# Final output projection's last column group (split accumulation, earlier residual load), a filler matmul in the first norm, and a shifted modulation schedule

A Trainium2 kernel in Tile, reviewed for correctness before it was run.

## The reference

~~~python
import math
import jax, jax.numpy as jnp
from jax import lax
import numpy as np
D_MODEL = 2048
BATCH = 1
SEQ = 256
DEPTH = 2
GRID_W = 64
CTX_LEN = 256
N_MIXERS = 2
N_RET_LAYERS = (DEPTH + 1) // 2
N_ATTN_LAYERS = DEPTH // 2
RET_HEADS = 8
RET_DK = D_MODEL // RET_HEADS
RET_DV = 2 * RET_DK
RET_CHUNK = 128
RET_QK_W = RET_HEADS * RET_DK
RET_V_W = RET_HEADS * RET_DV
RET_IN = 2 * RET_QK_W + 2 * RET_V_W
ATTN_HEADS = 16
ATTN_KV_HEADS = 4
ATTN_HEAD_DIM = D_MODEL // ATTN_HEADS
ATTN_GROUP = ATTN_HEADS // ATTN_KV_HEADS
WINDOW = 128
ATTN_BLOCK = 128
ATTN_Q_W = ATTN_HEADS * ATTN_HEAD_DIM
ATTN_KV_W = ATTN_KV_HEADS * ATTN_HEAD_DIM
ATTN_IN = 2 * ATTN_Q_W + 2 * ATTN_KV_W
ROPE_BASE = 10000.0
EPS = 1e-6
NEG_INF = -1e30
kernel_name = 'hybrid_retention_swa_prefix_dit'
def _rms_norm(x, gain):
    xf = x.astype(jnp.float32)
    y = xf * lax.rsqrt(jnp.mean(xf * xf, axis=-1, keepdims=True) + EPS)
    return (y * gain.astype(jnp.float32)).astype(x.dtype)
def _rope_axis(x, pos):
    n2 = x.shape[-1] // 2
    inv = ROPE_BASE ** (-jnp.arange(n2, dtype=jnp.float32) / n2)
    ang = pos.astype(jnp.float32)[:, None] * inv[None, :]
    cos, sin = jnp.cos(ang), jnp.sin(ang)
    xf = x.astype(jnp.float32)
    x1, x2 = xf[..., :n2], xf[..., n2:]
    return jnp.concatenate([x1 * cos - x2 * sin, x1 * sin + x2 * cos], axis=-1).astype(x.dtype)
def _rope_2d(x, row, col):
    half = x.shape[-1] // 2
    return jnp.concatenate([_rope_axis(x[..., :half], row), _rope_axis(x[..., half:], col)], axis=-1)
def _heads(t, n, d):
    b, l, _ = t.shape
    return t.reshape(b, l, n, d).transpose(0, 2, 1, 3)
def _retention_chunked(q, k, v, log_gamma, s0, inclusive):
    b, h, l, dk = q.shape
    dv = v.shape[-1]
    n = l // RET_CHUNK
    qc = q.reshape(b, h, n, RET_CHUNK, dk)
    kc = k.reshape(b, h, n, RET_CHUNK, dk)
    vc = v.reshape(b, h, n, RET_CHUNK, dv)
    idx = jnp.arange(RET_CHUNK, dtype=jnp.float32)
    diff = idx[:, None] - idx[None, :]
    allowed = (diff >= 0) if inclusive else (diff > 0)
    lg = log_gamma[:, None, None]
    decay = jnp.where(allowed[None], jnp.exp(lg * jnp.maximum(diff, 0.0)[None]), 0.0)
    scores = jnp.einsum('bhnid,bhnjd->bhnij', qc, kc) * decay[None, :, None]
    inner = jnp.einsum('bhnij,bhnjv->bhniv', scores, vc)
    q_w = jnp.exp(log_gamma[:, None] * (idx + 1.0)[None])[None, :, None, :, None]
    k_w = jnp.exp(log_gamma[:, None] * (RET_CHUNK - 1.0 - idx)[None])[None, :, None, :, None]
    chunk_decay = jnp.exp(log_gamma * RET_CHUNK)[None, :, None, None]
    xs = (jnp.moveaxis(qc * q_w, 2, 0), jnp.moveaxis(kc * k_w, 2, 0), jnp.moveaxis(vc, 2, 0))
    def step(state, blk):
        qb, kb, vb = blk
        out = jnp.einsum('bhid,bhdv->bhiv', qb, state)
        state = chunk_decay * state + jnp.einsum('bhjd,bhjv->bhdv', kb, vb)
        return state, out
    s_fin, cross = lax.scan(step, s0, xs)
    out = inner + jnp.moveaxis(cross, 0, 2)
    return out.reshape(b, h, l, dv), s_fin
def _retention_bidir(q, k, v, lg_f, lg_b, s0_f, s0_b):
    o_f, s_f = _retention_chunked(q, k, v, lg_f, s0_f, True)
    flip = lambda t: jnp.flip(t, axis=2)
    o_b, s_b = _retention_chunked(flip(q), flip(k), flip(v), lg_b, s0_b, False)
    return o_f + flip(o_b), s_f, s_b
def _retention_mixer(h_lat, h_ctx, w_in, logit_f, logit_b, norm_gain, w_out, row, col, with_ctx_out):
    lg_f = jax.nn.log_sigmoid(logit_f.astype(jnp.float32))
    lg_b = jax.nn.log_sigmoid(logit_b.astype(jnp.float32))
    def project(h):
        p = h @ w_in
        q = _heads(p[..., :RET_QK_W], RET_HEADS, RET_DK).astype(jnp.float32) * (RET_DK ** -0.5)
        k = _heads(p[..., RET_QK_W:2 * RET_QK_W], RET_HEADS, RET_DK).astype(jnp.float32)
        v = _heads(p[..., 2 * RET_QK_W:2 * RET_QK_W + RET_V_W], RET_HEADS, RET_DV).astype(jnp.float32)
        g = p[..., 2 * RET_QK_W + RET_V_W:]
        return q, k, v, g
    def finish(o, g):
        b, h, l, dv = o.shape
        on = o * lax.rsqrt(jnp.mean(o * o, axis=-1, keepdims=True) + EPS)
        on = on.transpose(0, 2, 1, 3).reshape(b, l, h * dv) * norm_gain.astype(jnp.float32)
        return (on.astype(g.dtype) * jax.nn.silu(g)) @ w_out
    q_c, k_c, v_c, g_c = project(h_ctx)
    q_l, k_l, v_l, g_l = project(h_lat)
    q_l = _rope_2d(q_l, row, col)
    k_l = _rope_2d(k_l, row, col)
    b = h_lat.shape[0]
    zeros = jnp.zeros((b, RET_HEADS, RET_DK, RET_DV), jnp.float32)
    o_c, s_f, s_b = _retention_bidir(q_c, k_c, v_c, lg_f, lg_b, zeros, zeros)
    o_l, _, _ = _retention_bidir(q_l, k_l, v_l, lg_f, lg_b, s_f, s_b)
    y_l = finish(o_l.astype(jnp.float32), g_l).astype(h_lat.dtype)
    y_c = finish(o_c, g_c).astype(h_ctx.dtype) if with_ctx_out else None
    return y_l, y_c
def _attn_out(o, g, w_out):
    b, _, _, l, _ = o.shape
    o = o.transpose(0, 3, 1, 2, 4).reshape(b, l, ATTN_Q_W)
    return (o * jax.nn.silu(g)) @ w_out
def _attention_mixer(h_lat, h_ctx, w_in, q_gain, k_gain, sink, w_out, row, col, with_ctx_out):
    qd, kvd = ATTN_Q_W, ATTN_KV_W
    scale = ATTN_HEAD_DIM ** -0.5
    sink_g = sink.astype(jnp.float32).reshape(ATTN_KV_HEADS, ATTN_GROUP)
    p_l = h_lat @ w_in
    q_l = _rms_norm(_heads(p_l[..., :qd], ATTN_HEADS, ATTN_HEAD_DIM), q_gain)
    k_l = _rms_norm(_heads(p_l[..., qd:qd + kvd], ATTN_KV_HEADS, ATTN_HEAD_DIM), k_gain)
    v_l = _heads(p_l[..., qd + kvd:qd + 2 * kvd], ATTN_KV_HEADS, ATTN_HEAD_DIM)
    g_l = p_l[..., qd + 2 * kvd:]
    q_l = _rope_2d(q_l, row, col)
    k_l = _rope_2d(k_l, row, col)
    b, _, l, _ = q_l.shape
    q_l = q_l.reshape(b, ATTN_KV_HEADS, ATTN_GROUP, l, ATTN_HEAD_DIM)
    p_c = h_ctx @ (w_in if with_ctx_out else w_in[:, qd:qd + 2 * kvd])
    off = qd if with_ctx_out else 0
    k_c = _rms_norm(_heads(p_c[..., off:off + kvd], ATTN_KV_HEADS, ATTN_HEAD_DIM), k_gain)
    v_c = _heads(p_c[..., off + kvd:off + 2 * kvd], ATTN_KV_HEADS, ATTN_HEAD_DIM)
    n_ctx = k_c.shape[2]
    nb = l // ATTN_BLOCK
    qb = q_l.reshape(b, ATTN_KV_HEADS, ATTN_GROUP, nb, ATTN_BLOCK, ATTN_HEAD_DIM)
    def band(t):
        tp = jnp.pad(t, ((0, 0), (0, 0), (ATTN_BLOCK, ATTN_BLOCK), (0, 0)))
        tp = tp.reshape(b, ATTN_KV_HEADS, nb + 2, ATTN_BLOCK, ATTN_HEAD_DIM)
        return jnp.concatenate([tp[:, :, :-2], tp[:, :, 1:-1], tp[:, :, 2:]], axis=3)
    kb, vb = band(k_l), band(v_l)
    s_win = jnp.einsum('bkgnid,bknjd->bkgnij', qb, kb).astype(jnp.float32) * scale
    s_ctx = jnp.einsum('bkgnid,bkcd->bkgnic', qb, k_c).astype(jnp.float32) * scale
    i_idx = jnp.arange(ATTN_BLOCK)[None, :, None]
    j_idx = jnp.arange(3 * ATTN_BLOCK)[None, None, :]
    n_idx = jnp.arange(nb)[:, None, None]
    q_pos = n_idx * ATTN_BLOCK + i_idx
    k_pos = n_idx * ATTN_BLOCK - ATTN_BLOCK + j_idx
    valid = (jnp.abs(q_pos - k_pos) <= WINDOW) & (k_pos >= 0) & (k_pos < l)
    s_win = jnp.where(valid, s_win, NEG_INF)
    sink_col = jnp.broadcast_to(sink_g[None, :, :, None, None, None], s_win.shape[:-1] + (1,))
    probs = jax.nn.softmax(jnp.concatenate([s_win, s_ctx, sink_col], axis=-1), axis=-1)
    p_win = probs[..., :3 * ATTN_BLOCK].astype(vb.dtype)
    p_ctx = probs[..., 3 * ATTN_BLOCK:3 * ATTN_BLOCK + n_ctx].astype(v_c.dtype)
    o_l = (jnp.einsum('bkgnij,bknjd->bkgnid', p_win, vb)
           + jnp.einsum('bkgnic,bkcd->bkgnid', p_ctx, v_c))
    o_l = o_l.reshape(b, ATTN_KV_HEADS, ATTN_GROUP, l, ATTN_HEAD_DIM)
    y_l = _attn_out(o_l, g_l, w_out)
    y_c = None
    if with_ctx_out:
        q_c = _rms_norm(_heads(p_c[..., :qd], ATTN_HEADS, ATTN_HEAD_DIM), q_gain)
        q_c = q_c.reshape(b, ATTN_KV_HEADS, ATTN_GROUP, n_ctx, ATTN_HEAD_DIM)
        s_c = jnp.einsum('bkgid,bkcd->bkgic', q_c, k_c).astype(jnp.float32) * scale
        sink_c = jnp.broadcast_to(sink_g[None, :, :, None, None], s_c.shape[:-1] + (1,))
        p_c_attn = jax.nn.softmax(jnp.concatenate([s_c, sink_c], axis=-1), axis=-1)[..., :n_ctx]
        o_c = jnp.einsum('bkgic,bkcd->bkgid', p_c_attn.astype(v_c.dtype), v_c)
        y_c = _attn_out(o_c, p_c[..., qd + 2 * kvd:], w_out)
    return y_l, y_c
def setup_inputs(seed: int = 0) -> dict:
    key = jax.random.key(seed)
    ks = jax.random.split(key, 20)
    f32 = jnp.float32
    def nrm(k, shape, s):
        return jax.random.normal(k, shape, f32) * s
    e = 5.0 + jnp.arange(RET_HEADS, dtype=f32)
    gamma_logit = jnp.log1p(-jnp.exp2(-e)) + e * math.log(2.0)
    return {
        'x': nrm(ks[0], (BATCH, SEQ, D_MODEL), 1.0),
        'c': nrm(ks[1], (BATCH, D_MODEL), 1.0),
        'ctx': nrm(ks[2], (BATCH, CTX_LEN, D_MODEL), 1.0),
        'c_ctx': nrm(ks[3], (D_MODEL,), 1.0),
        'norm_gain': 1.0 + nrm(ks[4], (DEPTH, D_MODEL), 0.1),
        'ada_w': nrm(ks[5], (DEPTH, D_MODEL, 3 * D_MODEL), 0.5 * D_MODEL ** -0.5),
        'ada_b': nrm(ks[6], (DEPTH, 3 * D_MODEL), 0.01),
        'ret_w_in': nrm(ks[7], (N_RET_LAYERS, D_MODEL, RET_IN), D_MODEL ** -0.5),
        'ret_decay_logit_fwd': gamma_logit[None] + nrm(ks[8], (N_RET_LAYERS, RET_HEADS), 0.1),
        'ret_decay_logit_bwd': gamma_logit[None] + nrm(ks[9], (N_RET_LAYERS, RET_HEADS), 0.1),
        'ret_norm_gain': 1.0 + nrm(ks[10], (N_RET_LAYERS, RET_V_W), 0.1),
        'ret_w_out': nrm(ks[11], (N_RET_LAYERS, RET_V_W, D_MODEL), RET_V_W ** -0.5),
        'attn_w_in': nrm(ks[12], (N_ATTN_LAYERS, D_MODEL, ATTN_IN), D_MODEL ** -0.5),
        'attn_q_gain': 1.0 + nrm(ks[13], (N_ATTN_LAYERS, ATTN_HEAD_DIM), 0.1),
        'attn_k_gain': 1.0 + nrm(ks[14], (N_ATTN_LAYERS, ATTN_HEAD_DIM), 0.1),
        'attn_sink': nrm(ks[15], (N_ATTN_LAYERS, ATTN_HEADS), 0.5),
        'attn_w_out': nrm(ks[16], (N_ATTN_LAYERS, ATTN_Q_W, D_MODEL), ATTN_Q_W ** -0.5),
    }
def reference(x, c, ctx, c_ctx, norm_gain, ada_w, ada_b, ret_w_in, ret_decay_logit_fwd,
              ret_decay_logit_bwd, ret_norm_gain, ret_w_out, attn_w_in, attn_q_gain,
              attn_k_gain, attn_sink, attn_w_out):
    l = x.shape[1]
    rows = l // GRID_W
    row = jnp.repeat(jnp.arange(rows, dtype=jnp.int32), GRID_W)
    col = jnp.tile(jnp.arange(GRID_W, dtype=jnp.int32), rows)
    c_act = jax.nn.silu(c)
    cc_act = jax.nn.silu(c_ctx)
    for i in range(DEPTH):
        j = i // N_MIXERS
        with_ctx_out = i < DEPTH - 1
        mod_l = c_act @ ada_w[i] + ada_b[i]
        mod_c = cc_act @ ada_w[i] + ada_b[i]
        sh_l, sc_l, gt_l = jnp.split(mod_l, 3, axis=-1)
        sh_c, sc_c, gt_c = jnp.split(mod_c, 3, axis=-1)
        h_l = _rms_norm(x, norm_gain[i]) * (1 + sc_l[:, None]) + sh_l[:, None]
        h_c = _rms_norm(ctx, norm_gain[i]) * (1 + sc_c) + sh_c
        if i % N_MIXERS == 0:
            y_l, y_c = _retention_mixer(h_l, h_c, ret_w_in[j], ret_decay_logit_fwd[j],
                                        ret_decay_logit_bwd[j], ret_norm_gain[j], ret_w_out[j],
                                        row, col, with_ctx_out)
        else:
            y_l, y_c = _attention_mixer(h_l, h_c, attn_w_in[j], attn_q_gain[j], attn_k_gain[j],
                                        attn_sink[j], attn_w_out[j], row, col, with_ctx_out)
        x = x + gt_l[:, None] * y_l
        if with_ctx_out:
            ctx = ctx + gt_c * y_c
    return x
_drawn_inputs = setup_inputs
def setup_inputs(seed=0):
    import zlib
    import numpy as np
    out = dict(_drawn_inputs(seed))
    spreads = {}
    factors = {'ada_b': 5.403,
     'ret_norm_gain': 2.837,
     'attn_q_gain': 8.0,
     'attn_k_gain': 8.0,
     'attn_sink': 8.0}
    for name, (base, spread) in spreads.items():
        noise = np.random.default_rng([zlib.crc32(name.encode()), seed]).standard_normal(out[name].shape)
        drawn = base * np.exp(spread * noise) if base else spread * noise
        out[name] = __import__('jax').numpy.asarray(drawn.astype(out[name].dtype))
    for name, factor in factors.items():
        out[name] = (out[name] * factor).astype(out[name].dtype)
    return out
~~~

## The kernel before

This version passed the check below.

Parts that the change does not touch are left out, as marked.

~~~python
import math
from contextlib import ExitStack
from itertools import chain
import numpy as np
import concourse.bass as bass
import concourse.tile as tile
from concourse import mybir
from concourse.masks import make_identity
from concourse._compat import with_exitstack
F32 = mybir.dt.float32
F32R = mybir.dt.float32r
BF16 = mybir.dt.bfloat16
AF = mybir.ActivationFunctionType
ALU = mybir.AluOpType
AX = mybir.AxisListType
PSUM = bass.MemoryType.PSUM
DRAM = bass.MemoryType.DRAM
D = 2048
KB = 16
T = 512
L = 256
H = 8
EPS = 1e-6
LOG2E = 1.4426950408889634
GAP1, GAP2 = 5, 2
ORDER = "q0 g0 q1 g1 q2 g2 q3 g3".split()
PUMP = 2
VORDER = ("X0 Z0 X1 Z1 X2 Z2 X3 Z3", "Y0 Z0 Y1 Z1 Y2 Z2 Z3 Y3", "X0 Y0 X1 Y1 X2 Y2 X3 Y3", "Y0 Y1 Y2 Y3")
WIDE_ADA = "1Y0 1Z0 1Z1 2Y3 3Y0 3Y1".split()
WIDE_SUMS = "0Z2 0X3 0Z3 1Y0 1Z0 1Y1 1Z1 1Y2 2Y2 2X3 2Y3 3Y0".split()
ASCALE = 128.0 ** -0.5
C_EXPN = 0
C_MASK = C_EXPN + 64
C_END = C_MASK + 256
V_C = 0
V_NG = V_C + 32
V_AB = V_NG + 32
V_LGT = V_AB + 96
V_SEL = V_LGT + 16
V_RG = V_SEL + 2
V_SINK = V_RG + 32
V_QG = V_SINK + 16
V_KG = V_QG + 128
V_END = V_KG + 128
@with_exitstack
def backbone(ctx: ExitStack, tc, xT_d, w0_d, wo0_d, w1_d, wo1_d, adaS_d, adaB_d,
             vec_d, cst_d, ropeR_d, ropeA_d, out_d, dbg=None):
    nc = tc.nc
    P = 128
    const = ctx.enter_context(tc.tile_pool(name="const", bufs=1))
    strm = ctx.enter_context(tc.tile_pool(name="strm", bufs=1))
    r1 = ctx.enter_context(tc.tile_pool(name="r1", bufs=1))
    ps_acc = ctx.enter_context(tc.tile_pool(name="ps_acc", bufs=5, space=PSUM))
    ps_m = ctx.enter_context(tc.tile_pool(name="ps_m", bufs=3, space=PSUM))
    dram = ctx.enter_context(tc.tile_pool(name="dram", bufs=1, space=DRAM))
    def acc_tile():
        return ps_acc.tile([P, 512], F32, name="acc", tag="acc")
    def m_tile():
        return ps_m.tile([P, 512], F32, name="pm", tag="pm")
    vec = const.tile([P, V_END], F32, name="vec")
    nc.sync.dma_start(out=vec[:, :V_RG], in_=vec_d[:, :V_RG])
    cst = const.tile([P, C_END], F32, name="cst")
    ident = const.tile([P, P], F32, name="ident")
    make_identity(nc, ident)
    ones = const.tile([P, 1], F32, name="ones")
    nc.vector.memset(ones, 1.0)
    two = const.tile([P, 1], F32, name="two")
    nc.vector.memset(two, 2.0)
    sixt = const.tile([P, 1], F32, name="sixt")
    nc.vector.memset(sixt, 1.0 / 16)
    mhalf = const.tile([P, 1], F32, name="mhalf")
    nc.vector.memset(mhalf, -0.5)
    cact = const.tile([P, KB, 2], F32, name="cact")
    sh0 = const.tile([P, KB, 2], F32, name="sh0")
    gs0 = const.tile([P, KB, 2], F32, name="gs0")
    gt0 = const.tile([P, KB, 2], F32, name="gt0")
    sh1 = const.tile([P, KB, 2], F32, name="sh1")
    gs1 = const.tile([P, KB, 2], F32, name="gs1")
    gt1 = const.tile([P, KB, 2], F32, name="gt1")
    gam = const.tile([P, 8, 8], F32, name="gam")
    gam16 = const.tile([P, 8, 8], F32, name="gam16")
    lg2 = const.tile([P, 16], F32, name="lg2")
    pin_t = const.tile([P, 1], F32, name="pin_t")
# ... lines 84 to 86 left out
    hT_h = r1.tile([P, KB, T], F32R, name="hT_h")
    hl = [None] * 8
    def h_l(kb):
        return hl[kb // 2][:, kb % 2, :]
    def h1(kb, s):
        return (hT_h[:, kb, :] if s else h_l(kb)).rearrange("p (a t) -> p a t", a=2)
    def sub(out, a, hi):
        return nc.vector.tensor_tensor(out=out, in0=a, in1=hi.bitcast(F32), op=ALU.subtract)
    def comb(out, a, b, op):
        return nc.vector.tensor_tensor(out=out, in0=a, in1=b, op=op)
    def split(hi, lo, src):
        nc.scalar.copy(hi, src)
        return sub(lo, src, hi)
    def hold(*after):
        st = ExitStack()
        for i in after:
# ... lines 103 to 106 left out
    def load_raw(src):
        t = strm.tile([P, 2, 512], F32, name="wraw", tag="wraw", bufs=5)
# ... lines 109 to 112 left out
    def split_w(raw):
        wh = strm.tile([P, 2, 512], F32R, name="wh", tag="wh", bufs=3)
        wl = strm.tile([P, 2, 512], F32R, name="wl", tag="wl", bufs=3)
# ... lines 116 to 118 left out
        return wh, wl
    def mm3(ps, a, b, start, stop, skip=False):
        (ah, al), (bh, bl) = a, b
        nc.tensor.matmul(ps, lhsT=ah, rhs=bh, start=start, stop=False, skip_group_check=skip)
        nc.tensor.matmul(ps, lhsT=ah, rhs=bl, start=False, stop=False, skip_group_check=skip)
        return nc.tensor.matmul(ps, lhsT=al, rhs=bh, start=False, stop=stop, skip_group_check=skip).ins
    def gemm_ws(w_d, chunk, nkp, moving, n, hook=None, pre=None, tail=1, raws=(), first=0):
        accs = [acc_tile()[:, :n] for _ in range(4)]
        w = {}
        for kp in range(first, nkp):
            if pre is not None:
                pre(kp)
            w[kp] = split_w(raws[kp]) if kp < len(raws) else load_w(w_d[chunk, kp])
            if kp < nkp - tail:
                kps = [kp]
            elif kp < nkp - 1:
                if hook is not None:
                    hook()
                continue
            else:
                kps = range(nkp - tail, nkp)
            for j in range(4):
                for kb in [2 * k + k2 for k in kps for k2 in range(2)]:
                    wh, wl = w[kb // 2]
                    js = slice(j * P, (j + 1) * P)
                    mm3(accs[j], (wh[:, kb % 2, js], wl[:, kb % 2, js]), moving(kb),
                        start=(kb == 2 * first), stop=(kb == 2 * nkp - 1))
            if hook is not None:
                hook()
        return accs
    def gemm_ws2(w_d, chunk, nkp, s, hook=None, pre=None, tail=1):
        accs = [acc_tile() for _ in range(4)]
        w = {}
        for kp in range(nkp):
            if pre is not None:
                pre(kp)
            w[kp] = load_w(w_d[chunk, kp])
            if nkp - tail <= kp < nkp - 1:
                continue
            kps = [kp] if kp < nkp - 1 else list(range(nkp - tail, nkp))
            def passes(js_, lo):
                for j in js_:
                    js = slice(j * P, (j + 1) * P)
                    for kb in [2 * k + k2 for k in kps for k2 in range(2)]:
                        wk = w[kb // 2][lo][:, kb % 2, js]
                        if lo:
                            nc.tensor.matmul(accs[j][:, 0:L], lhsT=wk, rhs=h1(kb, s)[:, 0],
                                             start=False, stop=(kb == 2 * nkp - 1))
                        else:
                            nc.tensor.matmul(accs[j], lhsT=wk, rhs=h1(kb, s).rearrange("p a t -> p (a t)"),
                                             start=(kb == 0), stop=False)
            for js_ in ([range(4)] if kp < nkp - 1 else [[j] for j in range(4)]):
                for lo in range(2):
                    passes(js_, lo)
            if hook is not None:
                hook()
        return accs
    def gemm_ts(w_d, chunk, nkp, stat, ntok, hook=None, pre=None):
        accs = [acc_tile() for _ in range(ntok)]
        for kp in range(nkp):
            if pre is not None:
                pre(kp)
            wh, wl = load_w(w_d[chunk, kp])
            for t in range(ntok):
                for k2 in range(2):
                    kb = 2 * kp + k2
                    mm3(accs[t], stat(kb, t), (wh[:, k2, :], wl[:, k2, :]),
                        start=(kb == 0), stop=(kb == 2 * nkp - 1))
            if hook is not None:
                hook()
        return accs
    def h_mov(kb):
        return hT_h[:, kb, :], h_l(kb)
    def h_stat(kb, t):
        s = slice(t * P, (t + 1) * P)
        return hT_h[:, kb, s], h_l(kb)[:, s]
    def h1_stat(kb, t):
        s = slice(t % 2 * P, (t % 2 + 1) * P)
        h = h1(kb, t // 2)
        return h[:, 0, s], h[:, 1, s]
    def rms_scale(pool, ssq_ps, n, inv_n):
        ms = pool.tile([P, n], F32, name="ms", tag=f"ms{n}", bufs=3)
        if not isinstance(ssq_ps, list):
            ssq_ps = [ssq_ps]
        nc.vector.tensor_scalar(out=ms, in0=ssq_ps[0], scalar1=inv_n, scalar2=EPS,
                                op0=ALU.mult, op1=ALU.add)
        for s in ssq_ps[1:]:
            nc.vector.scalar_tensor_tensor(out=ms, in0=s, scalar=inv_n, in1=ms,
                                           op0=ALU.mult, op1=ALU.add)
        rs = pool.tile([P, n], F32, name="rs", tag=f"rs{n}", bufs=3)
        nc.gpsimd.tensor_tensor(out=rs, in0=ms, in1=mhalf.to_broadcast([P, n]), op=ALU.pow)
        return rs
    def rstd_columns(pool, parts, b0, b1, inv_n):
        n = b1 - b0
        sp = m_tile()
        for i, p in enumerate(parts):
            for t in range(n):
                nc.tensor.matmul(sp[:, n * i + t:n * i + t + 1], lhsT=p[:, (b0 + t) * P:(b0 + t + 1) * P],
                                 rhs=ones, start=True, stop=True)
        return rms_scale(pool, [sp[:, n * i:n * i + n] for i in range(len(parts))], n, inv_n)
    def rstd_rows(rs, bp, b0, b1):
        for t in range(b1 - b0):
            nc.tensor.transpose(bp[:, (b0 + t) * P:(b0 + t + 1) * P], rs[:, t:t + 1].to_broadcast([P, P]), ident)
        return bp
    def token_rstd(pool, parts, blocks=(0, 4), between=None):
        b0, b1 = blocks
        rs = rstd_columns(pool, parts, b0, b1, 1.0 / D)
        bp = m_tile()
        if between is not None:
            behind = between()
        with tc.issue_after(behind) if between is not None else ExitStack():
            return rstd_rows(rs, bp, b0, b1)
    def modulate(t, kb, sh, dst, kinds=(0, 1)):
        for s in kinds:
            c = slice(s * L, (s + 1) * L)
            hi, lo = dst(s)
            last_hi[0] = nc.scalar.activation(hi, t[:, c], AF.Identity, bias=sh[:, kb, s:s + 1]).ins
            last = nc.vector.scalar_tensor_tensor(out=lo, in0=t[:, c], scalar=sh[:, kb, s:s + 1],
                                                  in1=hi.bitcast(F32), op0=ALU.add, op1=ALU.subtract)
        return last.ins
    def scaled(t, src, kb, gs, rB, kinds=(0, 1)):
        for s in kinds:
            c = slice(s * L, (s + 1) * L)
            nc.vector.scalar_tensor_tensor(out=t[:, c], in0=src[:, c], scalar=gs[:, kb, s:s + 1],
                                           in1=rB[:, c], op0=ALU.mult, op1=ALU.mult)
# ... lines 244 to 256 left out
    uB_d = dram.tile([7, H, P, 2, L], F32, name="uB_d")
    wS_d = dram.tile([4, 4, 4, P, 4, 256], F32, name="wS_d")
    SUMS = (((1, 0), (1, 1)), ((1, 0), (0, 0)), ((0, 0), (0, 1)), ((0, 1), (1, 1)))
# ... lines 260 to 274 left out
    x1_d = dram.tile([KB, P, L], F32, name="x1_d")
    v_d = dram.tile([H, P, 4, 512], F32, name="v_d")
    qk_d = dram.tile([4, P, 4, 512], F32, name="qk_d")
    pow_d = dram.tile([H, 255], F32, name="pow_d")
    skew_d = dram.tile([H, P * 255], F32, name="skew_d")
    gamT_d = dram.tile([2, 4, H, P], F32, name="gamT_d")
    crow_d = dram.tile([2, D], F32, name="crow_d")
    adap_cm = tc.tile_pool(name="adapA", bufs=1, side="right")
    adap = [adap_cm.__enter__()]
    pb_cm = tc.tile_pool(name="pb", bufs=1, side="right")
    pb = pb_cm.__enter__()
    def wide(tag, name, bufs=1):
        return pb.tile([P, 512], F32, name=name, tag=tag, bufs=bufs)
    xl = vec[:, V_LGT:V_LGT + 16]
    def sm(nm):
        return pb.tile([P, 16], F32, name=nm, tag=nm)
# ... lines 291 to 319 left out
    with tc.tile_pool(name="pa", bufs=1) as pa:
        x01 = pa.tile([P, 2, T], F32, name="x01")
        xp = [x01] + [r1.tile([P, 2, T], F32, name="xp", tag=f"hl{k}") for k in range(1, 8)]
        ssq2 = strm.tile([P, 2, 512], F32, name="ssq2", tag="wl", bufs=3)
        ssq2e = strm.tile([P, 2, 512], F32, name="ssq2e", tag="wh", bufs=3)
        sqb = pa.tile([P, 2, 2, 512], F32, name="sqb", tag="sg")
        ssq = wide("rows", "ssq")
        cpad = wide("cpad", "cpad").rearrange("p (k t) -> p k t", t=32)
        nc.gpsimd.memset(cpad, 0.0)
        nc.scalar.activation(cact.rearrange("p k t -> p (k t)"), vec[:, V_C:V_C + 32], AF.Silu)
        nc.vector.tensor_copy(cpad[:, :, 0:2], cact)
        ab1 = const.tile([P, KB], F32, name="ab1")
        nc.vector.tensor_scalar(out=ab1, in0=ab[:, 0, 1, :], scalar1=1.0, scalar2=None, op0=ALU.add)
        e = decay_exp()
        pe = [None]
        def after():
            return tc.issue_after(pe[0]) if pe[0] is not None else ExitStack()
        warm = m_tile()
        def keep_warm(src, n=512, out=warm):
            with after():
                pe[0] = nc.tensor.matmul(out[:, :n], lhsT=ident, rhs=src[:, :n], start=True, stop=True).ins
        for i in range(9):
            k0, nk = (2 * i, 2) if i < 7 else (i + 7, 1)
            src = xp[k0 // 2][:, k0 % 2:k0 % 2 + nk, :]
            nc.sync.dma_start(out=src, in_=xT_d[:, k0:k0 + nk, :])
            sq = sqb[:, i % 2, :nk, :] if i < 7 else ssq2e[:, i - 7:i - 6, :]
            keep_warm(src[:, 0, :])
            if i == 0:
                nc.scalar.activation(ssq2, src, AF.Square)
                continue
            nc.scalar.activation(sq, src, AF.Square)
            if i < 7:
                nc.vector.tensor_tensor(out=ssq2, in0=ssq2, in1=sq, op=ALU.add)
        nc.vector.tensor_tensor(out=ssq, in0=ssq2[:, 0, :], in1=ssq2[:, 1, :], op=ALU.add)
        nc.vector.tensor_tensor(out=ssq, in0=ssq, in1=ssq2e[:, 0, :], op=ALU.add)
        adaS0 = adaS_d[0].rearrange("g p j c -> (g p j c)").rearrange("(u g p j c) -> u g p j c", u=2, g=4, p=P, j=4)
        units = [[0], [1]] + [[2 * k, 2 * k + 1] for k in range(1, 8)]
        strips, raws = {}, {}
        def strip_load(u, gs_=range(4)):
            kbs = units[u]
            n = 256 * len(kbs)
            for g in gs_:
                t = pa.tile([P, 4, 512], F32, name="araw", tag="araw", bufs=7).rearrange("p j c -> p (j c)")[:, :4 * n]
                src = adaS_d[kbs[0] // 2, g] if n == 512 else adaS0[kbs[0], g]
                nc.sync.dma_start(out=t, in_=src.rearrange("p j c -> p (j c)"))
                raws[u, g] = t.rearrange("p (j c) -> p j c", j=4)
        def strip(u, gs_=range(4)):
            n = 256 * len(units[u])
            for g in gs_:
# ... lines 369 to 371 left out
                with after():
                    for j in range(4):
                        last = nc.tensor.matmul(strips[u][32 * j:32 * j + 32, :n], lhsT=cpad[:, 4 * g + j, :],
                                                rhs=raw[:, j, :n], start=(g == 0), stop=(g == 3))
                pe[0] = last.ins
# ... lines 377 to 384 left out
        def modulation(u, rB):
# ... lines 386 to 399 left out
            else:
                tv = pb.tile([P, 2, 2, 2], F32, name="tv", tag="tv", bufs=2)
# ... lines 402 to 412 left out
            if kbs[0] % 2 == 0:
                hl[kbs[0] // 2] = r1.tile([P, 2, T], F32R, name="hl", tag=f"hl{kbs[0] // 2}")
# ... lines 415 to 419 left out
        qk1 = pa.tile([P, 4, 512], F32, name="qk1", tag="sg")
# ... lines 421 to 431 left out
        ends = []
        def part1(kbs, js_=range(4)):
            wh, wl = w[1]
            for j in js_:
# ... lines 436 to 444 left out
                else:
                    out = qk1[:, j, :]
                    if kbs[-1] == KB - 1:
                        out = wide(f"x{j}", "qk1e")
                        ends.append(out)
                    last_lo[0] = nc.vector.tensor_tensor(out=out, in0=ps, in1=qk1[:, j, :], op=ALU.add).ins
        qk2 = [adap[0].tile([P, 2, 512], F32, name="qk2", tag=f"crow{j}") for j in range(2)]
        def part2(w, js_):
            wh, wl = w
            for j in js_:
                ps = m_tile() if j % 2 else acc_tile()
                js = slice(j * P, (j + 1) * P)
                with after():
                    for kb in range(2):
                        last = mm3(ps, (wh[:, kb, js], wl[:, kb, js]), h_mov(kb), start=(kb == 0), stop=(kb == 1))
                pe[0] = last
                nc.scalar.copy(qk2[j // 2][:, j % 2], ps)
        def crow_rows():
            crT = pb.tile([P, 32], F32, name="crT", tag="crT")
            cT = pb.tile([32, P], F32, name="cT", tag="cT")
            nc.gpsimd.tensor_copy(crT.rearrange("p (t k) -> p t k", t=2), cact.rearrange("p k t -> p t k"))
            cp = m_tile()
            with after():
                pe[0] = nc.tensor.transpose(cp[0:32, 0:P], crT, ident).ins
            nc.scalar.copy(cT, cp[0:32, 0:P])
            nc.scalar.dma_start(out=crow_d.rearrange("t (k p) -> (t k) p", p=P), in_=cT)
        strip_load(0)
        raw0 = load_raw(w0_d[0, 0])
        def first():
            strip(0)
            return pe[0]
        with after():
            bp = token_rstd(pb, [ssq2e[:, 1, :], ssq], between=first)
        w[0] = [strm.tile([P, 2, 512], F32R, name=nm, tag=nm, bufs=3) for nm in ("wh", "wl")]
        nc.scalar.copy(w[0][0], raw0)
        strip_copy(0)
        last = modulation(0, bp)
        keep_warm(x01[:, 1, :], out=qk0[3])
        with tc.issue_after(last):
            last_lo[0] = sub(w[0][1], raw0, w[0][0]).ins
        rB = wide("rB", "rB")
        nc.scalar.copy(rB, bp)
        strip_load(1, [0, 1])
        raw1 = load_raw(w0_d[3, 0])
# ... lines 489 to 519 left out
        for u in range(2, 9):
# ... lines 521 to 551 left out
            if u == 7:
# ... lines 553 to 558 left out
                gT = pb.tile([P, P], F32, name="gT", tag="dd")
# ... lines 560 to 574 left out
    def crow(pool, tag, t, q, queue=nc.sync):
        c = pool.tile([P, 1024], F32, name="crow", tag=tag)
        queue.dma_start(out=c, in_=crow_d[t, q * 1024:(q + 1) * 1024].unsqueeze(0).to_broadcast([P, 1024]))
        return c
    def ada_parts(parts, ntk):
        for layer, kind in parts:
            part = 3 * layer + kind - 2
            asum = const.tile([P, 2, KB, ntk], F32, name="asum", tag=f"asum{ntk}")
            for q in range(2):
# ... lines 584 to 588 left out
                for kb in range(KB):
                    raw = load_raw(adaB_d[16 * part + kb, q].rearrange("p (a c) -> p a c", a=2))
                    yield "load"
                    for t in range(ntk):
                        flat = raw.rearrange("p a c -> p (a c)")
                        junk = adap[0].tile([P, 1024], BF16, name="ajunk", tag="ajunk") if t < ntk - 1 else flat
# ... lines 595 to 605 left out
    sums = sum_jobs()
    def behind():
        return hold(*last_ev)
    def ada_call():
# ... lines 610 to 615 left out
    with tc.tile_pool(name="ph", bufs=1) as ph:
        S = [ph.tile([P, 8, 2, L], F32R, name=f"S{i}") for i in range(4)]
        def half(j):
            return (slice(0, L), slice(L, T))[j]
        def stat_jobs():
            def t2(i):
                return ph.tile([P, 2, 2, L], F32, name="vt", tag=f"T{i}")
# ... lines 623 to 640 left out
        class Pair:
            def __init__(self, h):
                self.h = h
                self.raws, self.vt, self.sp, self.acc = {}, {}, {}, {}
            def load(self, g, m, kp):
                for b in {"X0": (11,), "Z0": (11, 12), "Y1": (22,), "Z1": (22,), "X2": (21,), "Y2": (11,),
                          "Y3": ()}[f"{m}{g}"]:
                    if (g, b, kp) not in self.raws:
                        self.raws[g, b, kp] = load_raw(w0_d[3 * (self.h + b % 10 - 1) + 1, kp + 4 * (b // 20)])
            def form(self, g, m, kp):
                raws, vt = self.raws, self.vt
                if (g, m) == (0, "Z"):
                    vt[kp] = ph.tile([P, 2, 512], F32, name="vt", tag=f"T{kp}")
# ... lines 654 to 682 left out
            def tile(self, nm):
                return ph.tile([P, 2, 512], F32, name=nm, tag=nm)
            def join(self, g, m):
# ... lines 686 to 689 left out
                if (g, m) == (0, "X"):
                    self.q1 = self.tile("q1")
                    each(lambda t, a: nc.scalar.copy(self.q1[:, t], a))
                elif (g, m) == (0, "Z"):
                    self.e = self.tile("e")
                    each(lambda t, a: comb(self.e[:, t], a, self.q1[:, t], ALU.add))
                elif (g, m) == (1, "Z"):
                    self.f = self.tile("f")
# ... lines 698 to 701 left out
                elif (g, m) == (2, "X"):
                    x = self.tile("f")
# ... lines 704 to 732 left out
        count, last_st = [0], [None]
        def hook():
            count[0] += 1
            n = count[0]
# ... lines 737 to 747 left out
        for h, tags in ((2, ("e", "f")), (3, ("q1", "e"))):
            for j, a in enumerate(gemm_ws(w0_d, 3 * h, 8, h_mov, T, hook=hook, first=3 - h)):
                if j % 2 == 0:
                    t = ph.tile([P, 2, 512], F32, name="stash", tag=tags[j // 2])
# ... lines 752 to 766 left out
    adapB_cm = tc.tile_pool(name="adapB", bufs=1, side="right")
    adapB = adapB_cm.__enter__()
    pb_cm = tc.tile_pool(name="pb", bufs=1, side="right")
    pb = pb_cm.__enter__()
    r2 = ctx.enter_context(tc.tile_pool(name="r2", bufs=1))
    r2_h = r2.tile([P, 11, T], F32R, name="r2_h")
    r2_l = r2.tile([P, 11, T], F32R, name="r2_l")
    top = {}
    def open_top(name):
        top["cm"] = tc.tile_pool(name=name, bufs=1)
# ... lines 777 to 779 left out
    def open_slots(name):
        open_top(name)
        top["h"] = top["pool"].tile([P, 5, T], F32R, name=name + "_h")
        top["l"] = top["pool"].tile([P, 5, T], F32R, name=name + "_l")
# ... lines 784 to 793 left out
    def unit(m, u):
        if (m, u) not in units:
# ... lines 796 to 800 left out
            else:
                t = (r1 if n == "H" else top["pool"]).tile([P, 2, T], F32R, name="bop",
# ... lines 803 to 806 left out
    def raw_tile():
        i = ring[ring_n[0] % len(ring)]
        ring_n[0] += 1
        if i is None:
            return strm.tile([P, 2, 512], F32, name="wraw", tag="wraw", bufs=5)
        n, i = i
        return (r1 if n == "H" else top["pool"]).tile([P, 2, 512], F32, name="wraw",
# ... lines 814 to 822 left out
    if True:
        qkr = {}
        def fetch(h):
            last_ev[:] = None, None
            for i in range(2):
                qkr[h, i] = top["pool"].tile([P, 2, 512], F32, name="qkr", tag=f"t{i}")
                (nc.sync if h else nc.gpsimd).dma_start(out=qkr[h, i], in_=qk_d[h, :, i:i + 3:2])
        fetch(0)
        ropeR = pb.tile([P, 2, 68], F32, name="ropeR")
# ... lines 832 to 847 left out
        def qk_evac(ps, i, base):
# ... lines 849 to 851 left out
            sw = pb.tile([P, L], F32, name="sw", tag="sw", bufs=2)
            nc.scalar.copy(sw[0:64], ps[64:128, 0:L])
            nc.scalar.copy(sw[64:128], ps[0:64, 0:L])
            t1 = pb.tile([P, L], F32, name="t1", tag="t1", bufs=2)
# ... lines 856 to 862 left out
        def decays(h):
            rows = pb.tile([P, 512], F32, name="rows", tag="rows")
# ... lines 865 to 867 left out
            dd = pb.tile([P, P], F32, name="dd", tag="dd")
            nc.gpsimd.dma_start(out=dd, in_=skew_d[h, 127:127 + P * 254].rearrange("(p x) -> p x", x=254)[:, 0:P])
            return rows, dd
        def scores(h, base, kb, rows, dd):
            if True:
# ... lines 873 to 879 left out
                pt = pb.tile([P, T], F32, name="pt", tag="pt", bufs=2)
                o = 0
                if kb >= 2:
                    d2 = pb.tile([P, L], F32, name="d2", tag="d2")
# ... lines 884 to 903 left out
        def output(h, f, sg, ssq, gated):
# ... lines 905 to 911 left out
            sq = ssq if f == 0 else pb.tile([P, T], F32, name="osq", tag="ue", bufs=2)
# ... lines 913 to 917 left out
            if f:
                nc.gpsimd.tensor_tensor(out=ssq, in0=ssq, in1=sq, op=ALU.add)
        def spill(h, f, sg, bp):
            fb = 4 * h + f
            nc.vector.scalar_tensor_tensor(out=sg[f // 2][:, f % 2, :], in0=sg[f // 2][:, f % 2, :], scalar=rg[:, fb:fb + 1], in1=bp,
                                           op0=ALU.mult, op1=ALU.mult)
        def parts(h, u, k, to=None):
            a, b, c, d = (u[k2][:, :, L * t:L * t + L] for k2 in range(2) for t in range(2))
            def made(m, x, y, op):
                if 3 <= h < H - 1 and m != M6:
                    ue = top["pool"].tile([P, 2, L], F32, name="ue", tag=f"t{int(m == M1)}")
                else:
                    ue = pb.tile([P, 2, L], F32, name="ue", tag="ue", bufs=2)
# ... lines 931 to 945 left out
        def gates(h):
            return [(pb if h % 2 else top["pool"]).tile([P, 2, 512], F32, name="sg",
                                                        tag=f"sg{i}" if h % 2 else f"t{2 + i}") for i in range(2)]
        rd = {}
        def output_tasks(h, sg, gated=True):
            st = {}
            def first(f):
                if f == 0:
                    st["ssq"] = pb.tile([P, T], F32, name="ossq", tag="ossq")
                output(h, f, sg, st["ssq"], gated)
            def norm():
                st["rs"] = rstd_columns(pb, [st["ssq"]], 0, 4, 1.0 / 512)
            def last(f):
                if f == 0:
                    st["bp"] = rstd_rows(st["rs"], m_tile(), 0, 4)
# ... lines 961 to 970 left out
        def restore(h, i):
            src, sl = qkr[h, i], slice(i, i + 3, 2)
            with hold(last_lo[0], last_hi[0]):
                split(r2_h[:, sl, L:T], r2_l[:, sl, L:T], src[:, :, L:T])
                sw, t1 = (pb.tile([P, 2, L], F32, name=nm, tag="pt", bufs=2) for nm in ("sw", "t1"))
# ... lines 976 to 985 left out
        state = {"plan": None, "ada": None, "n": 0}
        def begin(plan, ada):
            state["plan"], state["ada"] = iter(plan), iter(ada)
        def hook():
            state["n"] += 1
            if state["n"] % 2 == 0 if state["n"] <= 32 else state["n"] % 5 < 4:
                next(sums, None)
            ada_step(next(state["ada"]))
            for x in next(state["plan"]):
                x()
        def dec(h):
            rd[h] = decays(h)
        def other_rows():
            (q,) = rows_at
            rows_at[1 - q] = [crow(pool, tag, t, 1 - q, nc.gpsimd)
                              for t, (pool, tag) in enumerate(((adapB, "crow"), (top["pool"], "t4")))]
        sg = None
        dec(0)
        for h in range(H):
            outs = output_tasks(h - 1, sg) if h else []
            sc, v, vs = score_tasks(h), lambda h=h: v_load(h), lambda h=h: v_split(h)
            dc = lambda h=h: dec(h)
            if h < 4:
                e = [lambda h=h, i=i: restore(h, i) for i in range(2)]
                ft = lambda h=h: fetch(h + 1) if h < 3 else None
                if h:
                    o0, o1, norm, l0, l1 = outs
                    plan = [[o0], [o1, dc, e[0]], [e[1]], [norm, v, ft], [sc[0]], [l0, sc[1]], [vs, sc[2]], [l1, sc[3]]]
                else:
                    plan = [[], [], [e[0], v], [e[1]], [ft, other_rows, sc[0]], [sc[1]], [vs, sc[2]], [sc[3]]]
                begin(plan, (4, 1, 1, 2, 1, 1, 1, 1) if h else (0, 0, 0, 1, 1, 1, 1, 0))
            else:
                o0, o1, norm, l0, l1 = outs
                begin([[o0], [o1], [dc], [norm, v], [], [l0], [l1, vs], []], (3, 3, 2, 2, 2, 2, 1, 1))
                accs = gemm_ws(w0_d, 3 * h, 8, h_mov, T, hook=hook, tail=2)
                evac(accs)
                if h == H - 1:
                    break
                begin([[], [], [], [sc[0]], [sc[1]], [sc[2]], [sc[3]], []], (1, 3, 3, 2, 2, 2, 2, 3))
            accs = gemm_ws(w0_d, 3 * h + 2, 8, h_mov, T, hook=hook, raws=early if h == 0 else ())
            sg = gates(h)
            for j in range(4):
                nc.scalar.activation(sg[j // 2][:, j % 2, :], accs[j], AF.Silu)
        left = list(jobs)
        assert not left, len(left)
        sg = gates(H - 1)
        outs = output_tasks(H - 1, sg, gated=False)
        plan = ([(M1, 2), (M1, 3)], sc[:2], sc[2:] + [(M1, 6)], outs[:1] + [(M1, 4), (M1, 5)],
                outs[1:2] + [(M4, 0), (M4, 1)], outs[2:3] + [(M4, 5), (M4, 6), (M4, 2), (M4, 3)], [],
                outs[3:] + [(M4, 4), (M1, 0), (M1, 1)])
        plan = iter(plan)
        def last_hook():
            for x in next(plan):
                prep(x[0], [x[1]]) if isinstance(x, tuple) else x()
        accs = gemm_ws(w0_d, 3 * H - 1, 8, h_mov, T, hook=last_hook, tail=2)
        for f in range(4):
            z = pb.tile([P, T], F32, name="z", tag="pt", bufs=2)
# ... lines 1043 to 1053 left out
    with tc.tile_pool(name="pc", bufs=1, side="right") as pc:
        x1 = pc.tile([P, KB, T], F32, name="x1")
        ssq = pc.tile([P, T], F32, name="ssq1")
        rB = pc.tile([P, T], F32, name="rB1")
        lat, cx = slice(0, L), slice(L, T)
        tmp = r1.tile([P, 2, 2, L], F32, name="tmp", tag="hl4")
        ngt = pc.tile([P, 8], F32, name="ngt")
# ... lines 1061 to 1065 left out
        def piece(accs, w, m, kq):
            wh, wl = (x.rearrange("p a (k c) -> p (a k) c", k=2) for x in w)
            for js in ([[0, 1]] if kq < 3 else [[0], [1]]):
                for lo in range(2):
                    for j in js:
                        for k in range(4):
# ... lines 1072 to 1076 left out
                            else:
                                nc.tensor.matmul(accs[j], lhsT=wk, rhs=b, start=(kq == 0 and k == 0), stop=False)
        def merged(out, acc, neg=False):
            if neg:
                nc.scalar.activation(out, acc[:, L:T], AF.Copy, scale=-1.0)
# ... lines 1082 to 1095 left out
        def residual(kbs, s):
# ... lines 1097 to 1099 left out
            for i, kb in enumerate(kbs):
# ... lines 1101 to 1105 left out
                if s == 0 or kb < 8:
                    square(kb, c)
        def stage(ms, weights, done, hook):
            for r in range(4):
                accs = {m: [(m_tile if m == M1 else acc_tile)() for _ in range(2)] for m in ms}
                n1, n2 = slice(2 * r, 2 * r + 2), slice(8 + 2 * r, 10 + 2 * r)
                for kq in range(4):
# ... lines 1113 to 1117 left out
                    if len(ms) == 1 and kq == 2:
                        next(sums, None)
        def single(m, src, done, hook):
            def weights(r, kq):
                yield split_w(quarter(src, r, kq))
# ... lines 1123 to 1174 left out
        tmp4 = top["pool"].tile([P, 2, 2, L], F32, name="tmp", tag="t4")
# ... lines 1176 to 1190 left out
        def latents(kb):
            if kb % 2 == 0:
                hl[kb // 2] = r1.tile([P, 2, T], F32R, name="hl", tag=f"hl{kb // 2}")
# ... lines 1194 to 1244 left out
    adap_cm = tc.tile_pool(name="adapC", bufs=1)
# ... lines 1246 to 1248 left out
    n1 = [0]
    def hook1(always=False):
        pump(PUMP)
        n1[0] += 1
        if always or n1[0] % 2:
            ada_step()
    with tc.tile_pool(name="pe", bufs=1, side="right") as pe:
        ropeA = pe.tile([P, 2, 2, P], F32, name="ropeA")
        nc.sync.dma_start(out=ropeA, in_=ropeA_d)
        sgT = pe.tile([P, KB, L], F32, name="sgT")
        nsink = pe.tile([P, 16], F32, name="nsink")
# ... lines 1260 to 1262 left out
        gtab = [ropeA, pe.tile([P, 2, 2, P], F32, name="ktab")]
        for i in (1, 0):
            tb, gv = gtab[i], gains[i]
            gsw = pe.tile([P, P], F32, name="gsw", tag="nsw", bufs=2)
# ... lines 1267 to 1273 left out
        def head_norm(ps, gain, tab, dst_h, dst_l):
# ... lines 1275 to 1277 left out
            ss = pe.tile([P, 4], F32, name="nss", tag="nss", bufs=2)
            nc.vector.reduce_sum(ss, sq, axis=AX.X)
            rs = rms_scale(pe, ss, 4, 1.0 / P)
            t1 = pe.tile([P, 4, P], F32, name="nt1", tag="nt1", bufs=2)
# ... lines 1282 to 1284 left out
            else:
                sw = pe.tile([P, 4, P], F32, name="nsw", tag="nsw", bufs=2)
# ... lines 1287 to 1322 left out
        def attend(c, t):
            s = 8 + 2 * (c % 2) + t
            st = {}
            def score(j):
                if j == 0:
                    st["prob"] = pe.tile([P, 4, 512], F32, name="prob", tag="prob")
                    for nm_ in ("nm", "sm", "es"):
                        st[nm_] = pe.tile([P, 4], F32, name=nm_, tag=nm_, bufs=2)
# ... lines 1331 to 1337 left out
                mx = pe.tile([P, 1], F32, name="mx", tag="mx", bufs=3)
# ... lines 1339 to 1362 left out
            def output():
                op = m_tile()
                cs = slice(c * P, (c + 1) * P)
                for kb in range(4):
                    mm3(op, (slot_h(4 + kb)[:, cs], slot_l(4 + kb)[:, cs]),
                        (slot_h(12 + kb)[:, :], slot_l(12 + kb)[:, :]), start=(kb == 0), stop=(kb == 3))
                ut = pe.tile([P, 4, P], F32, name="ut", tag="nt1", bufs=2)
                ts_ = slice(t * P, (t + 1) * P)
                nc.vector.tensor_tensor(out=ut, in0=op.rearrange("p (h t) -> p h t", h=4),
                                        in1=sgT[:, 4 * c:4 * c + 4, ts_], op=ALU.mult)
                u4 = hT_h[:, 4 * c:4 * c + 4, :].rearrange("p k (a t) -> p k a t", a=2)
                split(u4[:, :, 0, ts_], u4[:, :, 1, ts_], ut)
            for j in range(4):
                tasks.append(lambda j=j: score(j))
            tasks.append(normalise)
            tasks.extend([lambda: None] * GAP1)
            for kb in range(4):
                tasks.append(lambda kb=kb: turn(kb))
            tasks.extend([lambda: None] * GAP2)
            output.need = c
            tasks.append(output)
# ... lines 1384 to 1392 left out
                    attend(c, t)
        left = list(jobs)
        assert not left, len(left)
        for g in range(4):
            accs = gemm_ws2(wo1_d, g, 8, 1, pre=(lambda kp: pump(5 if kp < 6 else 100)) if g == 0 else None,
                            tail=1 if g < 3 else 2)
            for j in range(4):
                kb = 4 * g + j
                if j == 0:
                    if g == 0:
                        xo = pe.tile([P, 4, 512], F32, name="xo", tag="prob").rearrange("p (s j) t -> p s (j t)", s=2)
                    x4 = xo[:, g % 2].rearrange("p (j t) -> p j t", j=4)
                    nc.sync.dma_start(out=x4, in_=x1_d[kb:kb + 4].rearrange("k p t -> p k t"))
                xb = x4[:, j, :]
                if g == 3:
                    for c in (slice(L, T), slice(0, L)):
                        nc.vector.scalar_tensor_tensor(out=xb, in0=accs[j][:, c], scalar=gt1[:, kb, 0:1],
                                                       in1=xb, op0=ALU.mult, op1=ALU.add)
                    nc.scalar.dma_start(out=out_d[kb], in_=xb)
                    continue
                half = pe.tile([P, 4, P], F32, name="half", tag=("nsw", "nt1")[j % 2], bufs=2).rearrange("p h f -> p (h f)")[:, :L]
                nc.scalar.activation(half, accs[j][:, L:T], AF.Copy, scale=gt1[:, kb, 0:1])
                nc.vector.scalar_tensor_tensor(out=xb, in0=accs[j][:, 0:L], scalar=gt1[:, kb, 0:1],
                                               in1=xb, op0=ALU.mult, op1=ALU.add)
                nc.gpsimd.tensor_tensor(out=xb, in0=xb, in1=half, op=ALU.add)
                nc.scalar.dma_start(out=out_d[kb], in_=xb)
    adap_cm.__exit__(None, None, None)
    close_top()
def _rope_tables(n2):
    inv = (np.float32(10000.0) ** (-np.arange(n2, dtype=np.float32) / np.float32(n2))).astype(np.float32)
    rows = np.repeat(np.arange(4, dtype=np.float32), 64)
    cols = np.tile(np.arange(64, dtype=np.float32), 4)
# ... lines 1425 to 1430 left out
def _constants():
# ... lines 1432 to 1445 left out
    return cst, ropeR, ropeA
def _pieces(w, k2=2):
    k, n = w.shape
    return np.ascontiguousarray(
        w.reshape(k // (128 * k2), k2, 128, n // 512, 512).transpose(3, 0, 2, 1, 4))
def _layout(i):
# ... lines 1452 to 1479 left out
    a["vec"] = np.ascontiguousarray(np.concatenate([
        c2, colform(i["norm_gain"]), colform(i["ada_b"]),
        rep(i["ret_decay_logit_fwd"]), rep(i["ret_decay_logit_bwd"]),
        np.tile(np.eye(32, 2, dtype=np.float32), (4, 1)), colform(i["ret_norm_gain"]),
# ... lines 1484 to 1486 left out
_ORDER = ["xT", "w0", "wo0", "w1", "wo1", "adaS", "adaB", "vec", "cst", "ropeR", "ropeA"]
def kernel(**inputs):
# ... lines 1489 to 1493 left out
    args = [nc.dram_tensor(f"in_{k}", arrays[f"in_{k}"].shape, mybir.dt.from_np(arrays[f"in_{k}"].dtype),
                           kind="ExternalInput").ap() for k in _ORDER]
    args.append(nc.dram_tensor("out_T", (16, 128, 256), F32, kind="ExternalOutput").ap())
# ... lines 1497 to 1502 left out
~~~

## The change

The change shortens the ends of the kernel. In the last group of the output projection, column block 15 closes its accumulation after six weight pairs and folds that part into the residual while the last pairs still run; the remaining part goes to a fresh PSUM tile, so less work is left after the last matmul. The residual for that group is loaded before its GEMM. At the start, the last warming matmul moves between the two halves of the token-norm column sums to keep TensorE busy, and one modulation step in the first gate GEMM is taken later.

~~~diff
--- before.py
+++ after.py
@@ -145,9 +145,9 @@
                         start=(kb == 2 * first), stop=(kb == 2 * nkp - 1))
             if hook is not None:
                 hook()
         return accs
-    def gemm_ws2(w_d, chunk, nkp, s, hook=None, pre=None, tail=1):
+    def gemm_ws2(w_d, chunk, nkp, s, hook=None, pre=None, tail=1, ahead=None):
         accs = [acc_tile() for _ in range(4)]
         w = {}
         for kp in range(nkp):
             if pre is not None:
@@ -155,20 +155,32 @@
             w[kp] = load_w(w_d[chunk, kp])
             if nkp - tail <= kp < nkp - 1:
                 continue
             kps = [kp] if kp < nkp - 1 else list(range(nkp - tail, nkp))
+            def closes(j, kb):
+                return ahead is not None and j == 3 and kb == 2 * (nkp - tail) - 1
             def passes(js_, lo):
                 for j in js_:
                     js = slice(j * P, (j + 1) * P)
                     for kb in [2 * k + k2 for k in kps for k2 in range(2)]:
                         wk = w[kb // 2][lo][:, kb % 2, js]
                         if lo:
                             nc.tensor.matmul(accs[j][:, 0:L], lhsT=wk, rhs=h1(kb, s)[:, 0],
-                                             start=False, stop=(kb == 2 * nkp - 1))
+                                             start=False, stop=(kb == 2 * nkp - 1 or closes(j, kb)))
                         else:
                             nc.tensor.matmul(accs[j], lhsT=wk, rhs=h1(kb, s).rearrange("p a t -> p (a t)"),
                                              start=(kb == 0), stop=False)
+            if kp == nkp - 1 and ahead is not None:
+                ahead(accs[3])
+                accs[3] = acc_tile()
             for js_ in ([range(4)] if kp < nkp - 1 else [[j] for j in range(4)]):
+                if js_ == [3] and ahead is not None:
+                    js = slice(3 * P, 4 * P)
+                    for kb in [2 * k + k2 for k in kps for k2 in range(2)]:
+                        for n, (lo, t) in enumerate(((0, 0), (0, 1), (1, 0))):
+                            nc.tensor.matmul(accs[3][:, 0:L], lhsT=w[kb // 2][lo][:, kb % 2, js], rhs=h1(kb, s)[:, t],
+                                             start=(kb == 2 * kps[0] and n == 0), stop=(kb == 2 * nkp - 1 and n == 2))
+                    continue
                 for lo in range(2):
                     passes(js_, lo)
             if hook is not None:
                 hook()
@@ -207,23 +219,24 @@
                                            op0=ALU.mult, op1=ALU.add)
         rs = pool.tile([P, n], F32, name="rs", tag=f"rs{n}", bufs=3)
         nc.gpsimd.tensor_tensor(out=rs, in0=ms, in1=mhalf.to_broadcast([P, n]), op=ALU.pow)
         return rs
-    def rstd_columns(pool, parts, b0, b1, inv_n):
+    def rstd_columns(pool, parts, b0, b1, inv_n, fill=None):
         n = b1 - b0
         sp = m_tile()
         for i, p in enumerate(parts):
-            for t in range(n):
-                nc.tensor.matmul(sp[:, n * i + t:n * i + t + 1], lhsT=p[:, (b0 + t) * P:(b0 + t + 1) * P],
-                                 rhs=ones, start=True, stop=True)
+            with hold(fill(last) if i and fill is not None else None):
+                for t in range(n):
+                    last = nc.tensor.matmul(sp[:, n * i + t:n * i + t + 1], lhsT=p[:, (b0 + t) * P:(b0 + t + 1) * P],
+                                            rhs=ones, start=True, stop=True).ins
         return rms_scale(pool, [sp[:, n * i:n * i + n] for i in range(len(parts))], n, inv_n)
     def rstd_rows(rs, bp, b0, b1):
         for t in range(b1 - b0):
             nc.tensor.transpose(bp[:, (b0 + t) * P:(b0 + t + 1) * P], rs[:, t:t + 1].to_broadcast([P, P]), ident)
         return bp
-    def token_rstd(pool, parts, blocks=(0, 4), between=None):
+    def token_rstd(pool, parts, blocks=(0, 4), between=None, fill=None):
         b0, b1 = blocks
-        rs = rstd_columns(pool, parts, b0, b1, 1.0 / D)
+        rs = rstd_columns(pool, parts, b0, b1, 1.0 / D, fill)
         bp = m_tile()
         if between is not None:
             behind = between()
         with tc.issue_after(behind) if between is not None else ExitStack():
@@ -342,9 +355,10 @@
             k0, nk = (2 * i, 2) if i < 7 else (i + 7, 1)
             src = xp[k0 // 2][:, k0 % 2:k0 % 2 + nk, :]
             nc.sync.dma_start(out=src, in_=xT_d[:, k0:k0 + nk, :])
             sq = sqb[:, i % 2, :nk, :] if i < 7 else ssq2e[:, i - 7:i - 6, :]
-            keep_warm(src[:, 0, :])
+            if i < 8:
+                keep_warm(src[:, 0, :])
             if i == 0:
                 nc.scalar.activation(ssq2, src, AF.Square)
                 continue
             nc.scalar.activation(sq, src, AF.Square)
@@ -472,10 +486,14 @@
         raw0 = load_raw(w0_d[0, 0])
         def first():
             strip(0)
             return pe[0]
+        def fill(behind):
+            pe[0] = behind
+            keep_warm(xp[7][:, 1, :])
+            return pe[0]
         with after():
-            bp = token_rstd(pb, [ssq2e[:, 1, :], ssq], between=first)
+            bp = token_rstd(pb, [ssq2e[:, 1, :], ssq], between=first, fill=fill)
         w[0] = [strm.tile([P, 2, 512], F32R, name=nm, tag=nm, bufs=3) for nm in ("wh", "wl")]
         nc.scalar.copy(w[0][0], raw0)
         strip_copy(0)
         last = modulation(0, bp)
@@ -1012,9 +1030,9 @@
                     o0, o1, norm, l0, l1 = outs
                     plan = [[o0], [o1, dc, e[0]], [e[1]], [norm, v, ft], [sc[0]], [l0, sc[1]], [vs, sc[2]], [l1, sc[3]]]
                 else:
                     plan = [[], [], [e[0], v], [e[1]], [ft, other_rows, sc[0]], [sc[1]], [vs, sc[2]], [sc[3]]]
-                begin(plan, (4, 1, 1, 2, 1, 1, 1, 1) if h else (0, 0, 0, 1, 1, 1, 1, 0))
+                begin(plan, (4, 1, 1, 2, 1, 1, 1, 1) if h else (0, 0, 0, 1, 0, 1, 1, 1))
             else:
                 o0, o1, norm, l0, l1 = outs
                 begin([[o0], [o1], [dc], [norm, v], [], [l0], [l1, vs], []], (3, 3, 2, 2, 2, 2, 1, 1))
                 accs = gemm_ws(w0_d, 3 * h, 8, h_mov, T, hook=hook, tail=2)
@@ -1392,23 +1410,30 @@
                 for t in range(2):
                     attend(c, t)
         left = list(jobs)
         assert not left, len(left)
+        xo = pe.tile([P, 4, 512], F32, name="xo", tag="prob").rearrange("p (s j) t -> p s (j t)", s=2)
+        def gated(acc, kb, cs, x4):
+            xb = x4[:, kb % 4, :]
+            for c in cs:
+                nc.vector.scalar_tensor_tensor(out=xb, in0=acc[:, c], scalar=gt1[:, kb, 0:1],
+                                               in1=xb, op0=ALU.mult, op1=ALU.add)
         for g in range(4):
+            x4 = xo[:, g % 2].rearrange("p (j t) -> p j t", j=4)
+            if g < 3:
+                load = lambda kb, x4: nc.sync.dma_start(out=x4, in_=x1_d[kb:kb + 4].rearrange("k p t -> p k t"))
+            else:
+                load(12, x4)
             accs = gemm_ws2(wo1_d, g, 8, 1, pre=(lambda kp: pump(5 if kp < 6 else 100)) if g == 0 else None,
-                            tail=1 if g < 3 else 2)
+                            tail=1 if g < 3 else 2,
+                            ahead=None if g < 3 else lambda acc: gated(acc, 15, (slice(L, T), slice(0, L)), x4))
             for j in range(4):
                 kb = 4 * g + j
-                if j == 0:
-                    if g == 0:
-                        xo = pe.tile([P, 4, 512], F32, name="xo", tag="prob").rearrange("p (s j) t -> p s (j t)", s=2)
-                    x4 = xo[:, g % 2].rearrange("p (j t) -> p j t", j=4)
-                    nc.sync.dma_start(out=x4, in_=x1_d[kb:kb + 4].rearrange("k p t -> p k t"))
+                if j == 0 and g < 3:
+                    load(kb, x4)
                 xb = x4[:, j, :]
                 if g == 3:
-                    for c in (slice(L, T), slice(0, L)):
-                        nc.vector.scalar_tensor_tensor(out=xb, in0=accs[j][:, c], scalar=gt1[:, kb, 0:1],
-                                                       in1=xb, op0=ALU.mult, op1=ALU.add)
+                    gated(accs[j], kb, (slice(L, T), slice(0, L))[j == 3:], x4)
                     nc.scalar.dma_start(out=out_d[kb], in_=xb)
                     continue
                 half = pe.tile([P, 4, P], F32, name="half", tag=("nsw", "nt1")[j % 2], bufs=2).rearrange("p h f -> p (h f)")[:, :L]
                 nc.scalar.activation(half, accs[j][:, L:T], AF.Copy, scale=gt1[:, kb, 0:1])
~~~

## The check

The check is the build for the chip, then a run in the instruction-level simulator with its race detector on. The run must end, and the outputs must be finite and agree with the reference within bounds. The ways it can end:

A. it passes
B. a data race: two accesses to the same memory (SBUF, PSUM or DRAM) that nothing orders, a PSUM bank conflict among them
C. a semaphore race: a wait that different increments can meet, or an increment or clear that is not ordered with a wait and can change what the wait sees
D. deadlock or hang: instructions wait on each other for ever, whether the build finds the cycle, the simulator stops, or the run times out
E. NaN or inf turns up in an output or on the way
F. wrong values: finite, but they differ from the reference by more than the check allows
G. a read of memory that was never written or still holds another tile's data, or an access out of bounds
H. the build refuses the kernel: no space, an operand or instruction that the hardware rules do not allow, or a check of the builder such as low-precision accumulation
I. the chip stops the program with an error

## The review, before the run

**Split accumulation in `gemm_ws2` (g = 3, `nkp=8`, `tail=2`).** Trips 0–5 run one pair each, trip 6 loads and continues, and trip 7 has `kps=[6, 7]`. `closes` is true only for `j == 3`, `kb == 11`. That is the last low pass of trip 5, so the old `accs[3]` gets its stop on its last write. As before, the matmul with the stop writes only columns 0:L; the other blocks and the old version close the same way.

At trip 7, `ahead(accs[3])` reads both halves, which have been written for kb 0–11. `js_ == [3]` is false for `range(4)` and true only for the last list. The new tile receives (wh,hi), (wh,lo), (wl,hi) for kb 12–15, all in 0:L. That is 12 matmuls, with start at `kb == 12, n == 0` and stop at `kb == 15, n == 2`. These are the same three products as before, summed in one place.

Columns L:T of the new tile are never written. `(slice(L, T), slice(0, L))[j == 3:]` leaves only 0:L for j = 3, so nothing unwritten is read.

**PSUM slots.** `ps_acc` has 5 banks. Group 3 needs four tiles plus the fresh one. Even with the old `accs[3]` still being read, the fifth bank comes from group 2, whose evacuation does not depend on group 3. There is no cycle. VectorE reads the old bank while TensorE writes other banks.

**`xo` and the tag "prob" (one slot).** This place deserves the least trust. `pe.tile(..., tag="prob")` is now called before group 0's GEMM, whose `pre` still pumps attention tasks. Those tasks can call `tile()` for another "prob". A slot is bound at first write, and `xo` is first written by `load(kb, x4)` after that GEMM. By then the pumps have emitted the remaining tasks. The write order is still the last `prob`, then `xo`, as before, so neither a deadlock nor a stale read follows.

**Early load in group 3.** `load(12, x4)` overwrites `xo[:, 1]`, which group 1's output DMAs read. Both are tracked accesses of one tile, so the load waits for those DMAs, and they need nothing from group 3. `load` is bound in earlier trips and takes its arguments explicitly. `gated` uses `x4[:, kb % 4, :]`, which is row 3 for kb 15. Both of block 15's updates are in-place VectorE operations ahead of its output DMA. Each contribution is added exactly once.

**`rstd_columns` with `fill`.** `fill(last)` is evaluated only for i = 1, when `last` is bound. The TensorE order is part 0, the warming matmul, part 1: a chain with no cycle. `hold(None)` must be harmless; `hold(last_lo[0], last_ev[0])` is already used with `last_ev[:] = None, None`.

`xp[7][:, 1, :]` is kb 15, loaded at i = 8, and its slot is reused only later as `hl7`. `warm` now lives until the fill, alongside `sp`. `ps_m` has 3 banks, and `bp` is written only after `rs` exists, when `sp` has been read and `warm` is finished. Even if the strip takes the third bank, `bp` finds one free.

**Modulation schedule.** `(0,0,0,1,1,1,1,0)` and `(0,0,0,1,0,1,1,1)` both have 8 entries and total 4, so the later assertion on leftover jobs sees the same count. Cumulative steps lag by one at trips 4–6 only. `other_rows` at trip 4 needs `(q,) = rows_at` to hold one key. One step fewer by then makes the other half needed later, not earlier. The code that changes `rows_at` is not shown, so a small doubt remains. One raw weight tile may be held longer, but trips 0–2 already ran without a step.

**Also safe.** Operand dtypes stay F32R for the GEMM and F32 for warming. Each VectorE operation has one PSUM input. No new SBUF or PSUM pool space is taken. Splitting one fp32 sum in two does not move the result noticeably.

Chances: A 88%, B 2%, C 1%, D 3%, E 1%, F 2%, G 1%, H 2%, I 0%.

Forecast: A.

## The result

The version passed the check. It also gave the right result on a Trainium2 chip.

## Why

**Column block 15 in group 3.** With `nkp=8` and `tail=2`, `closes` holds only for `j == 3` and `kb == 11`. That is the last low pass of trip 5, so the first accumulator gets its stop on its last write. At trip 7, `ahead(accs[3])` folds kb 0–11 into the residual, and `accs[3] = acc_tile()` supplies a fresh tile for kb 12–15.

The fresh tile opens its own group with `start=(kb == 2 * kps[0] and n == 0)`, that is at kb 12. Had the start stayed at `kb == 0`, as in `passes`, no matmul would have opened it. By the PSUM page of the Trainium skill, a matmul without the first flag adds wherever an earlier matmul left the written bit set (not run).

The three products all go to columns 0:L. The final read is therefore cut by `(slice(L, T), slice(0, L))[j == 3:]`. Without that cut, L:T of the fresh tile would be read with nothing of this group written there (not run). Each of the 16 kb blocks enters the residual once.

**Accumulator banks.** `ps_acc` has 5 slots. Group 2 holds four. Group 3's first tile takes the fifth, and its other four, the fresh one included, can take group 2's slots as they are evacuated. The fresh tile therefore need not wait for the accumulator that `ahead` is reading, and while that one is still held the two lie in different banks. Group 2's evacuation needs its own sums, its residual load and the `half` slots, and none of these waits for group 3.

**`xo` and the tag "prob".** `xo` is now created before group 0's GEMM, whose `pre` still pumps attention tasks. The slot is bound at the first write, and that is still `load(kb, x4)` after the GEMM, guarded by `if j == 0 and g < 3`.

Loading group 0 early as well would have been dangerous if a first write of a `prob` was still among the pumped tasks. In code order `xo` would come first and hold the only slot until its stores, which follow the GEMM. The later `prob` write would wait for it, while the GEMM needs the attention output that comes from that `prob` (not run). The code shown does not tell whether such a task is still left then.

**Early load in group 3.** `load(12, x4)` rewrites `xo[:, 1]`, which group 1's stores read. Tile tracks both as accesses of one tile, so the load waits for those stores. They depend on nothing in group 3. The row is kept right by `xb = x4[:, kb % 4, :]`, which gives row 3 for kb 15.

**The filler matmul.** `fill(last)` runs only for i = 1, after `last` is bound, and `hold` places part 1's matmuls behind it. The added edges run from part 0's last matmul to the filler and from the filler to part 1, so they close no cycle. `warm` now lives beside `sp`. `bp` is first written after `rs`, which needs part 1, so by then both earlier tiles have had their last use in the code shown. Three `ps_m` slots suffice even if the strip takes one.

**Modulation schedule.** Old running counts are 0,0,0,1,2,3,4,4 and new ones 0,0,0,1,1,2,3,4. The total is 4 in both, so the later heads start after the same number of steps. At trip 4, `(q,) = rows_at` now runs after one step instead of two, and the run shows that this works.

**Not settled.** No run leaves out a single part of the change, so the pass covers all parts together. The bodies of `ada_step`, `pump` and `hold` are left out in places. No timing is shown, so the benefit is open.

## On a chip

The PSUM page of the Trainium skill says that data and written bits stay as an earlier kernel left them, and that a matmul with the first flag clears the written bits of its bank on the quadrants it writes; here the fresh accumulator's explicit start at kb 12 does that, whatever its bank held before. This version also gave the right result on a Trainium2 chip. That rests on the skill page, the code and the reported run; nothing shown says whether the change saved time there.

## The review in hindsight

The forecast was right. The deciding step was to separate creating a tile from binding its slot: "A slot is bound at first write, and `xo` is first written by `load(kb, x4)` after that GEMM." That closed the riskiest place. The column count for the fresh accumulator ("for j = 3, so nothing unwritten is read") and the bank count for its slot closed the next two.

Two steps are weaker than they look. "Both of block 15's updates" counts calls of `gated`; there are three VectorE instructions, L:T and 0:L in `ahead` and 0:L again at the end, all in place and in order. And "trips 0–2 already ran without a step" does not show that a step missing at trip 4 is harmless, since other weight tiles can be in flight there. The review did leave a small doubt on the schedule, which the run removed.

## What to carry to other kernels

When an accumulation is split over two PSUM tiles, check that the first gets its stop on its last write, that the second opens its own group, and that every read of the second covers only columns that were written in it. When a `tile()` call of a shared tag moves, find the first write of each tile of that tag, since that fixes who holds the slot. For a load moved earlier into a buffer in rotation, name the last readers of that half and check that they need nothing that comes after the load.
